# A change to a kernel

A Trainium2 kernel in raw Bass. Each change is traced through the code before it is run; then its result is given, and at the end why.

## The inputs

From the reference program:

~~~python
D_MODEL = 1024
BATCH = 1
SEQ = 512
DEPTH = 2
N_MIXERS = 2
N_A_LAYERS = (DEPTH + 1) // 2
N_B_LAYERS = DEPTH // 2
DIL_CONFIGS = ((128, 1), (512, 4), (2048, 16))
N_GROUPS = len(DIL_CONFIGS)
A_HEADS = 8
A_HEAD_DIM = 128
A_WIDTH = A_HEADS * A_HEAD_DIM
A_QKV_COLS = 3 * N_GROUPS * A_WIDTH
B_HEADS = 8
Q_LORA = 256
KV_LORA = 128
NOPE_DIM = 128
ROPE_DIM = 64
V_DIM = 128
QK_DIM = NOPE_DIM + ROPE_DIM
B_IN_COLS = Q_LORA + KV_LORA + ROPE_DIM
D_FF = 4 * D_MODEL
ROPE_THETA = 10000.0
EPS = 1e-6
Q_BLOCK = 128
NEG_FILL = -1e30
POOL_WINDOWS = (2, 4, 8, 16)
N_POOL_GROUPS = 4
POOL_GROUP_DIM = D_MODEL // 16
POOL_WIDTH = N_POOL_GROUPS * POOL_GROUP_DIM
HEAD_DIM = 64
N_Q_HEADS = D_MODEL // 128
N_KV_HEADS = 2
GROUP = N_Q_HEADS // N_KV_HEADS
Q_WIDTH = N_Q_HEADS * HEAD_DIM
KV_WIDTH = N_KV_HEADS * HEAD_DIM
WINDOW = 128
ROT_DIM = HEAD_DIM // 4
ROPE_THETA_2 = 500000.0
CONV_WIDTH = D_MODEL // 4
CONV_K = 3
N_BRANCHES = 3
FFN_K = 3
ALPHA = (2 * DEPTH) ** 0.25
def setup_inputs(seed=0):
    out = dict(first_inputs(seed))
    for name, value in second_inputs(seed + 1).items():
        if name != "x":
            out[name + "_2"] = value
    return out
def setup_inputs(seed=0):
    import zlib
    import numpy as np
    out = dict(_drawn_inputs(seed))
    spreads = {}
    factors = {'a_q_gain': 6.308,
     'a_k_gain': 5.762,
     'b_q_a_gain': 8.0,
     'b_kv_a_gain': 2.864,
     'b_q_gain': 8.0,
     'b_k_gain': 8.0,
     'pool_scale_2': 2.824,
     'attn_sinks_2': 59.568}
    for name, (base, spread) in spreads.items():
        noise = np.random.default_rng([zlib.crc32(name.encode()), seed]).standard_normal(out[name].shape)
        drawn = base * np.exp(spread * noise) if base else spread * noise
        out[name] = __import__('jax').numpy.asarray(drawn.astype(out[name].dtype))
    for name, factor in factors.items():
        out[name] = (out[name] * factor).astype(out[name].dtype)
    return out
~~~

## The kernel

This version passes the check below. Parts that the changes do not touch are left out, as marked.

~~~python
from contextlib import ExitStack, contextmanager
import numpy as np
import concourse.bass as bass
from concourse import mybir
F32 = mybir.dt.float32
F32R = mybir.dt.float32r
BF16 = mybir.dt.bfloat16
I32 = mybir.dt.int32
ALU = mybir.AluOpType
ACT = mybir.ActivationFunctionType
AX_X = mybir.AxisListType.X
P = 128
S = 512
D = 1024
KT = D // P
# ... lines 16 to 20 left out
NSQ = 4
# ... lines 22 to 25 left out
UP_SETS = D_FF2 // P // 2
# ... lines 27 to 30 left out
H_SCALE = 64.0 ** -0.5
# ... lines 32 to 34 left out
C_IDENT, C_ONES, C_MEAN, C_ROT, C_HALF, C_SWAP = (P * n for n in range(6))
# ... lines 36 to 38 left out
P_MIX, P_FFN, P_AQK, P_BQA, P_BKVA = 0, 16, 32, 38, 40
# ... lines 40 to 44 left out
N_LPAR = L_TAPS + 3 * 4 * UP_SETS
L_MIX = N_LPAR
N_LALL = N_LPAR + 2 * P
A_PAIR = dict(slab=18, group=6, sq=12, qk=12)
# ... lines 49 to 56 left out
H_PARTS = ((0, 3), (3, 2), (5, 2), (7, 4))
H_TWIST = {3: 2, 5: 2, 7: 2}
H_STEPS = 16
HALVES = (slice(0, 256), slice(256, 512))
GATE_LEAD = 10
# ... lines 62 to 68 stand in the diff
class Pos:
    def __init__(self, n, terms=()):
        self.n, self.terms = n, tuple(terms)
    def __add__(self, k):
        return Pos(self.n + k, self.terms)
    def inside(self, per, i):
        return Pos(self.n, self.terms + ((per, i),)) if per else self
    def times(self, k):
        return Pos(self.n * k, [(per * k, i) for per, i in self.terms])
    def value(self, k=0):
        v = self.n + k
        for per, i in self.terms:
            v = i * per + v
        return v
    def mod(self, m):
        assert all(per % m == 0 for per, _ in self.terms), (m, self.n)
        return self.n % m
# ... lines 86 to 88 left out
class Counts:
    NAMES = ("slab", "group", "split", "sq", "qk", "att", "ts", "hl", "ln", "up", "pre", "tw")
    def __init__(self):
        self.at = {name: Pos(0) for name in self.NAMES}
    def take(self, name, k=1):
        at = self.at[name]
        self.at[name] = at + k
        return at
    @contextmanager
    def stage(self, **adds):
        start = dict(self.at)
# ... lines 100 to 105 left out
    def loop(self, eng, runs, adds):
        start = dict(self.at)
# ... lines 108 to 125 left out
def add_waits(eng, sem, pos, k=0):
    if pos.terms or pos.n + k > 0:
        eng.wait_ge(sem, pos.value(k))
def block_program(nc, n_slabs, x_in, weights, consts, tables, masks_a, swaps_a, gains, table_h, layer_in, posn, out):
    with ExitStack() as ctx:
        def sb(name, shape, dt=F32):
            return ctx.enter_context(nc.sbuf_tensor(name, shape, dt))
        def sem(name):
            return ctx.enter_context(nc.semaphore(name))
        XT = sb("XT", [P, KT, S])
        HH = sb("HH", [P, KT, S], F32R)
# ... lines 137 to 144 left out
        lpar = sb("lpar", [P, N_LALL])
# ... lines 146 to 152 left out
        def tiles(at, n=1):
# ... lines 154 to 159 left out
        mean_w, rot_w = cst[:, C_MEAN:C_MEAN + P], cst[:, C_ROT:C_ROT + P]
# ... lines 161 to 164 left out
        sq = tiles3(7, NSQ)
# ... lines 166 to 231 left out
        XT4 = XT[:, :, :].rearrange("p (n k) s -> p n k s", k=2)
# ... lines 233 to 254 left out
        rsH, dsq = tiles(37), tiles(38)
        sq8 = tuple(tiles(at) for at in (20, 21, 22, 23, 21, 13, 14, 15))
        t1H, t2H = tiles(40), tiles(41)
        ps = ctx.enter_context(nc.psum_tensor("ps", [P, 8, S], F32))
        psf = ps[:, :, :].rearrange("p b s -> p (b s)")
# ... lines 260 to 269 left out
        split_src, split_hi, split_done = sem("split_src"), sem("split_hi"), sem("split_done")
        sq_ready, sq_used = sem("sq_ready"), sem("sq_used")
        sq_low, qk_kept, ones_ready = sem("sq_low"), sem("qk_kept"), sem("ones_ready")
        ts_ready = sem("ts_ready")
# ... lines 274 to 294 left out
        gx_sum, gx_hi, gx_done = sem("gx_sum"), sem("gx_hi"), sem("gx_done")
        vt_ready, vt_turned = sem("vt_ready"), sem("vt_turned")
        h_ready = sem("h_ready")
        ln_half, ln_mean, ln_x, ln_tile = sem("ln_half"), sem("ln_mean"), sem("ln_x"), sem("ln_tile")
        ln_rest, ln_off, ln_ms, ln_dsq = sem("ln_rest"), sem("ln_off"), sem("ln_ms"), sem("ln_dsq")
# ... lines 300 to 306 stand in the diff
        tw_first, tw_copied = sem("tw_first"), sem("tw_copied")
        up_sum, up_hi, up_done = sem("up_sum"), sem("up_hi"), sem("up_done")
        up_tap, up_a, up_gate = sem("up_tap"), sem("up_a"), sem("up_gate")
        y_ready, silu_ready = sem("y_ready"), sem("silu_ready")
        block = ctx.enter_context(nc.Block())
        def held(eng, sem):
            eng.sem_inc(sem, 1)
        def bank(g, n):
            return ps[:, 4 * g.mod(2) + n, :]
        def flat(g, at, n):
            base = 4 * S * g.mod(2) + at
            return psf[:, base:base + n]
        def h_bank(g, at):
            return (4 * g.mod(2) + at) % 8
        def h_scores(g, j, h, w):
            return ps[:, h_bank(g, 4 + j % 2), h * w:(h + 1) * w]
        def h_turned(g, at, n):
            base = h_bank(g, 6) * S + at
            return psf[:, base:base + n]
        def h_out(g):
# ... lines 327 to 341 left out
        def m_scores(j):
            return ps[:, (0, 4, 1)[j % 3], :]
        def tw_bank(g, n):
            return ps[:, 4 * g.mod(2) + n, :].rearrange("p (n t) -> p n t", t=256)
# ... lines 346 to 360 left out
        def m_out(j):
            return ps[:, 3 + 4 * (j % 2), 0:P]
        def wait_set_free(eng, g):
            eng.wait_ge(acc_free[g.mod(2)], g.div(2).times(FREE).value(FREE))
        def wait_taken(eng, g, parts=FREE):
            eng.wait_ge(acc_free[g.mod(2)], g.div(2).times(FREE).value(FREE + parts))
# ... lines 367 to 369 left out
        def _(sp):
            def x_piece(n):
                sp.dma_start(XT[:, 2 * n:2 * n + 2, :], x_in[:, 2 * n:2 * n + 2, :]).then_inc(x_load[n], 16)
# ... lines 373 to 394 left out
            for a, b in pieces:
                done += b - a
                sp.wait_ge(x_final, done)
                sp.dma_start(out[:, a:b, :], XT[:, a:b, :]).then_inc(out_done, 16)
# ... lines 399 to 412 left out
        def _(act):
# ... lines 414 to 417 left out
            def high_part(s, w=SLAB):
                n = s.mod(SLOTS)
                act.wait_ge(w_load[n], s.div(SLOTS).times(16).value(16))
# ... lines 421 to 423 left out
            def less_high_part(s, w=SLAB):
                n = s.mod(SLOTS)
                at = 256 if twisted(s) else 0
                act_f(wl[:, n, at:w], raw[:, n, at:w], ACT.Identity, scale=-1.0).then_inc(w_hi, 1)
# ... lines 428 to 443 left out
            def write_high(dst, src, s):
                act.wait_ge(split_src, s.value(1))
                act_f(dst, src, ACT.Copy).then_inc(split_hi, 1)
            def first_norm(gain):
                n, s, second = c.take("sq", KT), c.take("split", KT), c.take("split", KT)
# ... lines 449 to 454 left out
                def square(t):
                    act_f(sq_first[:, t, :], XT[:, t, :], ACT.Square).then_inc(sq_ready, 1)
# ... lines 457 to 485 left out
                act_f(rs_first, rs_first, ACT.Exp, scale=-0.5).then_inc(ts_ready, 1)
# ... lines 487 to 507 left out
            def gained_high(gain, t):
                act_f(HH[:, t, :], XT[:, t, :], ACT.Identity, scale=par[:, gain + t:gain + t + 1]).then_inc(split_hi, 1)
            def enter_first(gain):
                g, n = c.at["group"] + (-2), c.at["sq"]
                for t in range(4):
# ... lines 513 to 515 left out
                    act_f(sq[:, t, :], XT[:, t, :], ACT.Square).then_inc(sq_ready, 1)
            def enter_second(gain):
# ... lines 518 to 525 left out
                for t in range(4, KT):
                    act_f(sq_late[t - 4], XT[:, t, :], ACT.Square).then_inc(sq_ready, 1)
            def enter_scale():
                g = c.at["group"]
                act.wait_ge(sq_used, c.at["sq"].value(0))
                act_f(rsn, bank(g, 0), ACT.Ln, scale=1.0 / D, bias=cst[:, C_EPS6:C_EPS6 + 1])
                act.drain()
                act_f(rsn, rsn, ACT.Exp, scale=-0.5).then_inc(ts_ready, 1)
                c.take("ts")
            def a_squares(n, tiles_in, first):
                for t in (first, first + 1):
                    add_waits(act, sq_used, n, t - 1)
                    act_f(sq[:, t, :], tiles_in(t), ACT.Square)
                    act_f(sq_hi[:, t % 2, :], tiles_in(t), ACT.Square).then_inc(sq_ready, 1)
# ... lines 540 to 551 left out
            def a_rms(g, n, q, first):
# ... lines 553 to 558 left out
                for t in (first, first + 1):
                    act_f(rs[:, t, :], rs[:, t, :], ACT.Exp, scale=-0.5).then_inc(rs_ready, 1)
# ... lines 561 to 574 left out
            def a_gaps(pair):
                act.wait_ge(ap_g, pair + 1)
                act_f(st_exp, st_gap, ACT.Exp).then_inc(ap_w, 1)
# ... lines 578 to 598 left out
            def a_pair(pair, before, second):
# ... lines 600 to 611 left out
                act_f(vA[:, :, :], ps[:, 4 * g.mod(2):4 * g.mod(2) + 4, :], ACT.Copy).then_inc(acc_free[g.mod(2)], FREE)
# ... lines 613 to 630 left out
            def twist_square(k, i, sp):
# ... lines 632 to 636 left out
                act_f(MH[:, 2 * i:2 * i + 2, :], tw_out, ACT.Square).then_inc(split_hi, 2)
# ... lines 638 to 649 left out
            def ffn(between, layer):
                s0, k0 = c.at["slab"], c.take("tw", 12).n
                def first_quarter():
                    for half in range(2):
                        g, last = set_of(4, *((enter_scale, 3) if half == 0 else ()))
                        s = c.take("split", 4)
                        for t in range(4):
# ... lines 657 to 662 left out
                            act_f(MH[:, 4 * half + t, :], relu[:, t % 2, :], ACT.Square).then_inc(split_hi, 1)
# ... lines 664 to 698 left out
            second = first_norm(P_MIX)
# ... lines 700 to 717 left out
            for t, width in enumerate((256, 128)):
# ... lines 719 to 722 left out
                act_f(rs[:, t, :], rs[:, t, :], ACT.Exp, scale=-0.5).then_inc(lat_rs, 1)
# ... lines 724 to 735 left out
            def m_gained(b, n, first, pair, gain):
                return act_f(m_in[pair % 2][:, first:first + n, :], ps[:, b:b + n, :], ACT.Identity,
                             scale=par[:, gain:gain + 1])
            def m_query_high(b, pair, h):
                act_f(q_hi[pair % 2][h], ps[:, b, :], ACT.Identity, scale=par[:, P_BQK:P_BQK + 1]).then_inc(mn_hi, 1)
            def m_key_high(b, pair, h):
                act_f(k_hi[pair % 2][h], ps[:, b, :], ACT.Copy).then_inc(mn_hi, 1)
            def m_values(b, pair):
                return act_f(vM2[pair % 2][:, :, :], ps[:, b:b + 2, :].rearrange("p b (t s) -> p (b t) s", s=256), ACT.Copy)
            def m_key_scale(b, pair):
# ... lines 746 to 751 left out
                act_f(dst, dst, ACT.Exp, scale=-0.5).then_inc(mp_rs, 1)
            def m_query_scale(b, pair):
# ... lines 754 to 759 left out
                act_f(dst, dst, ACT.Exp, scale=-0.5).then_inc(mp_rs, 1)
# ... lines 761 to 820 left out
            def m_copy(j):
                act.wait_ge(att_t, (a + j).value(1))
                act_f(pTM[:, j % 2, :], ps[:, 2, :], ACT.Copy).then_inc(att_c, 1)
            def m_exp(j):
                act.wait_ge(att_m, (a + j).value(1))
                act_f(smM[j % 3], smM[j % 3], ACT.Exp, scale=q_scale(j), bias=col[:, 2 + j % 2:3 + j % 2],
# ... lines 827 to 830 left out
            def m_exps(j):
# ... lines 832 to 837 left out
                for k, at in enumerate((2, 4, 6)):
# ... lines 839 to 846 left out
            def copy_high(s, first, g):
                for t in range(4):
                    wait_taken(act, g, t + 1)
                    act_f(HH[:, first + t, :], XT[:, first + t, :], ACT.Copy).then_inc(split_hi, 1)
# ... lines 851 to 854 left out
            act.wait_ge(ang_ready, 1)
            act_f(sinH, ang, ACT.Sin)
            act_f(cosH, red, ACT.Sin).then_inc(trig_ready, 1)
            def closing(nslab, beta, end=False):
# ... lines 859 to 865 stand in the diff
                    if t == 4 and not end:
                        high_parts(s + 1, nslab - 3)
                    if t == 7 and not end:
                        high_part(s + (nslab - 2))
# ... lines 870 to 874 left out
                        wait_taken(act, g, t - 3)
                    act_f(sq8[t], XT[:, t, :], ACT.Square).then_inc(sq_ready, 1)
                first, second = HALVES
                act.wait_ge(ln_last, ln.value(1))
# ... lines 879 to 898 stand in the diff
                    if t == 0 and not end:
                        act_f(HH[:, 0, second], XT[:, 0, second], ACT.Identity, bias=bias).then_inc(split_hi, 1)
                        less_high_part(s + (nslab - 2))
                        continue
                    if end:
                        act_f(XT[:, t, :], XT[:, t, :], ACT.Identity, bias=bias).then_inc(x_final, 1)
                        continue
                    act_f(HH[:, t, :], XT[:, t, :], ACT.Identity, bias=bias).then_inc(split_hi, 1)
# ... lines 907 to 940 left out
            def up_twisted(first, sets, more):
# ... lines 942 to 946 left out
                for i in range(2 * sets):
# ... lines 948 to 950 left out
                    for t in range(2):
                        tap = L_TAPS + 4 * (2 * UP_SETS + first + i // 2) + 2 * t + i % 2
                        act_f(up_y[:, t, :], up_out[:, t, :], ACT.Identity, scale=lpar[:, tap:tap + 1])\
# ... lines 954 to 1022 left out
            for layer in turns(c, DEPTH2, H_LAYER):
                hl = c.take("hl")
                g, last = set_of(4, done=2 if layer else 0)
                act.wait_ge(h_ready, hl.value(1))
                act.dma_start(lpar[:, :], layer_in[layer]).then_inc(layer_load, 16)
# ... lines 1028 to 1038 left out
                def values_out():
                    act.wait_ge(vt_turned, hl.value(1))
# ... lines 1041 to 1065 left out
                act.wait_ge(layer_load, hl.times(16).value(16))
                for t in range(2):
                    act.wait_ge(mix_done, hl.times(2).value(t + 1))
# ... lines 1069 to 1083 left out
                def exp_heads(j, a):
# ... lines 1085 to 1088 left out
                    for h in range(2):
                        op = act_f(smH[:, j % 3, h * w:(h + 1) * w], smH[:, j % 3, h * w:(h + 1) * w], ACT.Exp,
                                   scale=H_SCALE, bias=col[:, b + 16 + h:b + 17 + h],
# ... lines 1092 to 1098 left out
                def high(j):
                    act.wait_ge(att_o, (a + j).value(1))
                    at = slice((j % 4) * P, (j % 4 + 1) * P)
                    if j >= 4:
                        act.wait_ge(low_done, hl.times(H_STEPS).value(j - 3))
# ... lines 1104 to 1109 left out
                for i in range(H_STEPS + 3):
# ... lines 1111 to 1130 left out
                    for n, at in ((1, 5), (2, 10)):
                        if i == at:
                            act.wait_ge(w_load[(s + (SLOTS + n)).mod(SLOTS)], (s + (SLOTS + n)).div(SLOTS).times(16).value(16))
# ... lines 1134 to 1175 left out
        def _(pe):
            c = Counts()
            mm = nc.tensor.matmul
            def wait_low(s):
                slot, turns = s.mod(SLOTS), s.div(SLOTS)
                if slot >= FIRST_LOW:
                    pe.wait_ge(w_lo[slot], turns.times(16).value(16))
                elif turns.terms or turns.n:
                    pe.wait_ge(w_lo[slot], turns.times(16).value(0))
# ... lines 1185 to 1203 left out
            def features(nslab, xh, xl, ready, first=0, n_tiles=4, width=512, per_slab=2, between=None, at=1, inside=None,
                         high_ready=None, each_bank=False):
                n_k = nslab * per_slab
                def body(g, slot, k, kt):
                    if 0 < kt < 4 and high_ready is not None:
                        high_ready(1, kt)
                        for t in range(n_tiles):
                            at = k * width + t * P
                            for w in (wh, wl):
                                mm(bank(g, t), w[:, slot, at:at + P], xh[:, first + kt, :], start=False, stop=False,
                                   skip_group_check=True)
                        ready(kt)
                        for t in range(n_tiles):
                            at = k * width + t * P
                            op = mm(bank(g, t), wh[:, slot, at:at + P], xl[:, first + kt, :], start=False, stop=False,
                                    skip_group_check=True)
                        return op
                    if kt == 0 and high_ready is not None:
# ... lines 1222 to 1228 left out
                        for t in range(n_tiles):
                            mm(bank(g, t), wh[:, slot, t * P:(t + 1) * P], xl[:, first, :], start=False, stop=False,
                               skip_group_check=True)
                        return None
                    ready(kt)
                    for t in range(n_tiles):
                        if each_bank and kt == 0:
                            pe.wait_ge(acc_free[g.mod(2)], g.div(2).times(FREE).value(t + 1))
                        at = k * width + t * P
                        for w, x in ((wh, xh), (wh, xl), (wl, xh)):
                            op = mm(bank(g, t), w[:, slot, at:at + P], x[:, first + kt, :],
                                    start=(kt == 0 and w is wh and x is xh), stop=(kt == n_k - 1 and w is wl),
                                    skip_group_check=high_ready is not None)
# ... lines 1242 to 1261 left out
            def keep_clock(g, k):
                for _ in range(k):
                    mm(bank(g, 3), ones, cst[:, 0:S], start=True, stop=True)
# ... lines 1265 to 1273 left out
            def scale_read():
                pe.wait_ge(ts_ready, c.at["ts"].value(0))
# ... lines 1276 to 1518 left out
            mm(ps[:, 2, :], swap_w, m_in[0][:, 2, :], start=True, stop=True).then_inc(mp_turned, 1)
# ... lines 1520 to 1525 left out
            def m_score(j):
                pair, h, r = j // M_PER, j // 4 % 2, slice((j % 4) * P, (j % 4 + 1) * P)
# ... lines 1528 to 1545 left out
            def m_transpose(j):
# ... lines 1547 to 1549 left out
                for b in range(4):
                    op = nc.tensor.transpose(ps[:, 2, b * P:(b + 1) * P], smM[j % 3][:, b * P:(b + 1) * P], ident)
# ... lines 1552 to 1597 left out
            pe.wait_ge(mp_low, M_STEPS)
            features(4, MH, ML, nothing)
            features(4, MH, ML, nothing)
            ffn(1)
            c.take("split", KT)
# ... lines 1603 to 1609 stand in the diff
                    for k in range(2):
                        kt, at = 2 * j + k, k * 512 + t * P
                        for w, x in ((wh, xh), (wh, xl), (wl, xh)):
                            op = mm(bank(g, t), w[:, slot, at:at + P], x[:, kt, :],
                                    start=(kt == 0 and w is wh and x is xh), stop=(kt == n_k - 1 and w is wl))
                    return op
                wait_set_free(pe, g)
                for j in range(nslab - 2):
# ... lines 1618 to 1621 left out
                    if j == 0:
                        wait_set_free(pe, gl)
                        pe.wait_ge(ln_half, ln.value(1))
                        mm(bank(gl, 0), half_w, t1H, start=True, stop=True).then_inc(ln_mean, 1)
                for t in range(4):
# ... lines 1627 to 1629 left out
                        op = products(j, t)
                        if t == 3:
                            op.then_inc(w_used, 1)
                    if t < 3:
                        op.then_inc(ln_tile, 1)
                pe.wait_ge(ln_rest, ln.value(1))
# ... lines 1636 to 1642 stand in the diff
                for k, b in enumerate((2, 0)):
                    pe.wait_ge(ln_sum, ln.times(2).value(k + 1))
                    mm(bank(gl, b)[:, HALVES[k]], mean_w, sq8[KT - 1][:, HALVES[k]], start=True, stop=True)\
                        .then_inc(ln_ms, 1)
                if end:
                    kept = (bank(g, 0), bank(g, 1), bank(g, 2), bank(g, 3), bank(gl, 3))
                    for dst, t in zip(kept, END_ORDER[3:]):
                        mm(dst, ident, XT[:, t, :], start=True, stop=False)
                    pe.wait_ge(off_ready, 1)
                    for dst in kept:
                        mm(dst, ident, t2H, start=False, stop=True).then_inc(centred, 1)
                else:
                    keep_clock(gl, 2)
                return c.take("split", KT)
            def high_of(s, ln=None):
                def wait(half, kt=0):
                    if half == 0 and ln is not None:
                        pe.wait_ge(hi_half, ln.value(1))
                    else:
                        pe.wait_ge(split_hi, (s + kt).value(1))
                return wait
            def down_pair(ready):
                g, s = c.take("group", 2), c.take("slab", 4)
                for j in range(2):
                    for half in range(2):
# ... lines 1668 to 1671 left out
                        for k in range(2):
                            kt = 2 * j + k
                            ready(kt)
                            for t in range(4):
                                at = k * 512 + t * P
                                for w, x in ((wh, MH), (wh, ML), (wl, MH)):
                                    op = mm(bank(g + half, t), w[:, slot, at:at + P], x[:, kt, :],
                                            start=(kt == 0 and w is wh and x is MH), stop=(kt == 3 and w is wl),
                                            skip_group_check=True)
                        op.then_inc(w_used, 1)
            def up_part(first, sets, ready, high_ready=None):
                s = c.at["split"]
                n_twist = H_TWIST.get(first, 0)
                if n_twist:
                    at = c.at["tw"].n - 24
                    if at % (2 * H_SUMS) == 0:
                        pe.wait_ge(up_done, 4 * (at // (2 * H_SUMS)) + 4)
# ... lines 1689 to 1699 left out
                if first != H_PARTS[-1][0]:
                    features(sets, MH, ML, nothing)
            for layer in turns(c, DEPTH2, H_LAYER):
                hl = c.take("hl")
                entered = c.at["split"] + (-KT)
                features(4, HH, HL, split_ready(entered),
                         high_ready=high_of(entered, c.at["ln"] + (-1) if layer else None))
                def rotate(g, first, n, at=0):
                    for t in range(at, at + n):
                        pe.wait_ge(kq_ready, hl.times(5).value(first + t + 1))
                        mm(bank(g, t), rot_w, qh[:, (first + t + 4) % 5, :], start=True, stop=True).then_inc(rot_done, 1)
                def turn_values(g):
                    pe.wait_ge(vt_ready, hl.value(1))
# ... lines 1713 to 1727 left out
                a = c.take("att", H_STEPS)
# ... lines 1729 to 1740 left out
                def mix():
                    g = c.take("group")
                    wait_set_free(pe, g)
                    pe.wait_ge(layer_load, hl.times(16).value(16))
                    for t in range(2):
                        pe.wait_ge(pool_ready, hl.times(2).value(t + 1))
                        mm(bank(g, t), lpar[:, L_MIX + t * P:L_MIX + (t + 1) * P], pooled[:, t, :], start=True, stop=True)\
                            .then_inc(mix_done, 1)
                def score(j):
                    t, n = j // 4, j % 4
                    keys = slice(0, P) if n == 0 else slice((n - 1) * P, (n + 1) * P)
                    w = P if n == 0 else 2 * P
                    if j == 0:
                        pe.wait_ge(qh_done, hl.times(5).value(5))
                        pe.wait_ge(mix_taken, hl.times(2).value(2))
# ... lines 1756 to 1770 left out
                def output(j):
# ... lines 1772 to 1774 left out
                    if j > 0:
                        pe.wait_ge(att_out, hl.times(H_STEPS).value(j))
# ... lines 1777 to 1815 left out
        def _(dve):
            c = Counts()
            v = nc.vector
            def split(count, make, buf, dst, own=False):
                s = c.take("split", count)
                add_waits(dve, split_done, s, 0)
                for t in range(count + 1):
                    if t < count:
                        if t >= NHF:
                            dve.wait_ge(split_done, (s + t).value(1 - NHF))
                        make(t, buf[:, t % NHF, :]).then_inc(split_src, 1)
# ... lines 1827 to 1832 left out
            def a_lows(n, first):
                for t in (first, first + 1):
                    dve.wait_ge(sq_ready, (n + t).value(1))
                    v.tensor_tensor(sq_lo[:, t % 2, :], sq[:, t, :], sq_hi[:, t % 2, :], ALU.subtract).then_inc(sq_low, 1)
            def first_norm(gain):
                n, s, second = c.take("sq", KT), c.take("split", KT), c.at["split"]
                g = c.take("group") + 1
                c.take("pre")
                dve.sem_inc(split_src, KT)
# ... lines 1842 to 1868 left out
                dve.wait_ge(ts_ready, c.take("ts").value(1))
                scaled = lambda first: lambda t, tile: v.scalar_tensor_tensor(
# ... lines 1871 to 1892 left out
            def enter_second(gain):
                s, n = c.take("split", KT), c.take("sq", KT)
                c.take("pre", 2)
                dve.sem_inc(split_src, KT)
# ... lines 1897 to 1904 left out
                v.tensor_tensor(sq[:, 0, :], sq[:, 0, :], sq_late[0], ALU.add).then_inc(pre_ready, 1)
            def scale_ready():
                dve.wait_ge(ts_ready, c.take("ts").value(1))
# ... lines 1908 to 2031 left out
            def twist_raw(k, s):
                n = s.mod(SLOTS)
                for m in range(2):
                    dve.wait_ge(w_load[n + m], s.div(SLOTS).times(16).value(16))
# ... lines 2036 to 2047 left out
            def gate_raw(u, s):
                n, (t, _, _) = s.mod(SLOTS), unit(u)
                dve.wait_ge(w_load[n], s.div(SLOTS).times(16).value(16))
# ... lines 2051 to 2139 left out
            def ffn(after_first, layer):
                k0, s0 = c.take("tw", 12).n, c.at["slab"]
                def twist_quarter(q):
                    k, sp = k0 + 4 * (q - 1), c.take("split", 8)
                    s = c.at["slab"]
                    dve.sem_inc(split_src, 8)
# ... lines 2146 to 2153 left out
                def first_quarter():
                    for half in range(2):
# ... lines 2156 to 2160 left out
                        dve.sem_inc(split_src, 4)
# ... lines 2162 to 2313 left out
            def m_query_low(b, pair, h):
                dve.wait_ge(mn_hi, 4 * (pair - M_SPLIT) + 1 + h)
                v.scalar_tensor_tensor(out=q_lo[pair % 2][h], in0=ps[:, b, :], scalar=par[:, P_BQK:P_BQK + 1],
                                       in1=q_hi[pair % 2][h], op0=ALU.mult, op1=ALU.subtract).then_inc(mn_low, 1)
            def m_key_low(b, pair, h):
                dve.wait_ge(mn_hi, 4 * (pair - M_SPLIT) + 3 + h)
                v.tensor_tensor(k_lo[pair % 2][h], ps[:, b, :], k_hi[pair % 2][h], ALU.subtract).then_inc(mn_low, 1)
            def m_top(j):
# ... lines 2322 to 2326 left out
                v.tensor_tensor_reduce(out=smM[j % 3], in0=m_scores(j), in1=rs_k[pair % 2][:, h, :], scale=B_SCALE, scalar=NEG,
# ... lines 2328 to 2337 left out
            def m_low(j):
                dve.wait_ge(att_h, (a + j).value(1))
                at = slice((j % 4) * P, (j % 4 + 1) * P)
# ... lines 2341 to 2347 left out
            def reduced(dst, shift):
                v.tensor_scalar(t1H, dst, 1.0 / TWO_PI, 0.25 * shift, ALU.mult, ALU.add)
                dve.drain()
                v.tensor_scalar(t1H, t1H, ROUND, ROUND, ALU.add, ALU.subtract)
                dve.drain()
                for part in (6.28125, 0.0019350051879882812, 3.0199157663446332e-07):
                    v.scalar_tensor_tensor(out=dst, in0=t1H, scalar=-part, in1=dst, op0=ALU.mult, op1=ALU.add)
# ... lines 2355 to 2361 left out
            v.tensor_copy(t2H, posf.bitcast(I32))
            dve.drain()
            v.tensor_scalar(ang, t2H, cst[:, C_FREQ:C_FREQ + 1], None, ALU.mult)
            v.tensor_scalar(red, t2H, cst[:, C_FREQ:C_FREQ + 1], None, ALU.mult)
# ... lines 2366 to 2369 left out
            def copy_low(s, first):
                for t in range(4):
                    dve.wait_ge(split_hi, (s + t).value(first + 1))
                    v.tensor_tensor(HL[:, first + t, :], XT[:, first + t, :], HH[:, first + t, :], ALU.subtract)\
# ... lines 2374 to 2376 left out
            c.take("split", KT)
            copy_low(stream, 4)
            dve.sem_inc(split_src, KT)
            dve.wait_ge(trig_ready, 1)
            v.tensor_scalar(cosH, cosH, cst[:, C_ISROT:C_ISROT + 1], cst[:, C_NOTROT:C_NOTROT + 1], ALU.mult, ALU.add)
# ... lines 2382 to 2388 stand in the diff
                dve.drain()
                add(t1H, x[0], x[1])
                add(t2H, x[2], x[3])
                dve.drain()
                add(t1H, t1H, t2H).then_inc(ln_half, 1)
                dve.wait_ge(ln_mean, ln.value(1))
                for t in range(4):
                    v.tensor_tensor(x[t], x[t], bank(gl, 0), ALU.subtract).then_inc(ln_x, 1)
                for t in range(4, KT):
                    if scale is None:
                        v.tensor_tensor(x[t], x[t], bank(gl, 0), ALU.subtract)
                    else:
                        v.scalar_tensor_tensor(out=x[t], in0=x[t], scalar=scale, in1=bank(gl, 0),
# ... lines 2402 to 2408 left out
                for t in range(4, KT):
                    if t == KT - 1:
                        break
                    dve.wait_ge(ln_tile, ln.times(3).value(t - 3))
                    add(x[t], bank(g, t - 4), x[t]).then_inc(acc_free[g.mod(2)], 1)
                    if t > 4:
                        dve.drain()
                        op = add(t1H, x[4], x[5]) if t == 5 else add(t1H, t1H, x[t])
# ... lines 2417 to 2421 left out
                first, second = HALVES
                wait_used(dve, s + (nslab - 1))
                add(x[KT - 1][:, first], bank(g, 3)[:, first], x[KT - 1][:, first]).then_inc(ln_last, 1)
                add(x[KT - 1][:, second], bank(g, 3)[:, second], x[KT - 1][:, second]).then_inc(acc_free[g.mod(2)], 1)
                dve.wait_ge(sq_half, ln.value(1))
# ... lines 2427 to 2436 stand in the diff
                                                  scalar=lpar[:, gamma + t:gamma + t + 1],
                                                  in1=rsH[:, at], op0=ALU.mult, op1=ALU.mult)
                p = c.take("split", KT)
                def low(t):
                    dve.wait_ge(split_hi, (p + t).value(1))
                    v.scalar_tensor_tensor(out=HL[:, t, :], in0=x[t], scalar=lpar[:, beta + t:beta + t + 1],
# ... lines 2443 to 2462 stand in the diff
                            dve.wait_ge(centred, t + 1 - 2)
                        scaled(END_ORDER[t + 1] if end else t + 1).then_inc(split_src, 1)
                    if t + 2 < (3 if end else KT):
                        op = off(t + 2)
                        if t + 3 == KT:
                            op.then_inc(acc_free[gl.mod(2)], FREE)
                    if not end:
                        low(t)
                    dve.drain()
                if end:
                    return
                for t in range(KT):
                    bias = lpar[:, beta + t:beta + t + 1]
                    v.tensor_scalar(x[t], x[t], bias, None, ALU.add).then_inc(x_final, 1)
            def up_input_sums(n):
                x11, x21, x12, x22 = (XT[:, odd:KT:2, at].rearrange("p (a b) t -> p a b t", b=2)
                                      for odd in range(2) for at in HALVES)
# ... lines 2480 to 2490 left out
            def up_twisted(first, sets, more):
# ... lines 2492 to 2495 left out
                for i in range(2 * sets):
# ... lines 2497 to 2503 left out
                    for t in range(2):
                        dve.wait_ge(up_tap, 2 * (k + i - 24) + t + 1)
                        for w in (1, 0):
                            at = L_TAPS + 4 * (w * UP_SETS + first + i // 2) + 2 * t + i % 2
# ... lines 2508 to 2510 left out
                            v.scalar_tensor_tensor(out=y, in0=up_out[:, t, 0:S - 2 + w], scalar=lpar[:, at:at + 1], in1=y,
# ... lines 2512 to 2518 left out
                    v.tensor_tensor(up_hf, up_silu, up_y[:, 1, :], ALU.mult).then_inc(split_src, 1)
# ... lines 2520 to 2522 left out
            def down_before_twist(sets, scale):
                k, s = c.at["tw"].n, c.at["slab"] + 2 * sets
                twist_raw(k, s)
                residual(sets, 0, scale)
# ... lines 2527 to 2529 left out
                residual(sets, 1, scale)
                twist_raw(k + 2, s + 4)
            def up_part(first, sets):
# ... lines 2533 to 2545 left out
                for k in range(n_twist, sets):
# ... lines 2547 to 2549 left out
                    def tap(w, t):
                        at = L_TAPS + 4 * (w * UP_SETS + first + k) + t
                        return lpar[:, at:at + 1]
                    for w in (1, 0):
                        for t in range(4):
                            if w:
                                dve.wait_ge(y_ready, n.times(4).value(t + 1))
# ... lines 2557 to 2562 left out
                    def make(t, tile):
                        dve.wait_ge(silu_ready, n.times(2).value(t + 1))
# ... lines 2565 to 2574 left out
            for layer in turns(c, DEPTH2, H_LAYER):
                hl, hl_slab = c.take("hl"), c.at["slab"]
# ... lines 2577 to 2603 left out
                def rope(t):
                    g, n = (gq, t + 1) if t < 4 else (gkv, 0)
                    dve.wait_ge(rot_done, hl.times(5).value(n + 1))
                    v.tensor_tensor(t1H, qh[:, t, :], cosH, ALU.mult)
                    v.tensor_tensor(t2H, bank(g, t % 4), sinH, ALU.mult).then_inc(acc_free[g.mod(2)], 1)
# ... lines 2609 to 2637 left out
                dve.wait_ge(layer_load, hl.times(16).value(16))
# ... lines 2639 to 2651 left out
                dve.sem_inc(split_src, 2)
# ... lines 2653 to 2656 left out
                def gated():
                    for t in range(2):
                        v.tensor_tensor(hfH[:, t, :], gb[:, t, :], cy[:, t, :], ALU.mult).then_inc(split_src, 1)
# ... lines 2660 to 2717 left out
                for half in range(2):
                    for b, k in enumerate((1, 2, 1)):
# ... lines 2720 to 2738 left out
                        else:
                            dve.wait_ge(gate_ready, hl.times(4).value(4))
# ... lines 2741 to 2748 left out
                        for t in range(5):
# ... lines 2750 to 2752 left out
                            if t >= 1:
                                m = mg[:, half * 4 + t - 1, :]
                                op = v.tensor_tensor(m, m, sg[:, t - 1, :], ALU.add)
                                if b == 2:
                                    op.then_inc(split_src, 1)
# ... lines 2758 to 2836 left out
        for first, sets in H_PARTS:
# ... lines 2838 to 2922 left out
        for at, name in ((L_LN1G, "ln1_g_2"), (L_LN1B, "ln1_b_2"), (L_LN2G, "ln2_g_2"), (L_LN2B, "ln2_b_2")):
# ... lines 2924 to 2956 left out
~~~

## The check

Each version is built for the chip and then run in the instruction-level simulator with its race detector on. The run must end, and the outputs must be finite and agree with the reference within bounds. A version can fail by a data race, a semaphore race, a deadlock, NaN or inf, wrong values, a read of memory that it has not written, or a refusal by the build. The simulator fills memory that was never written with NaN and refuses most reads of bytes that still belong to an earlier tile. The race detector takes semaphore waits and drains, with what follows from them, as order. Queue order serves between TensorE's matmuls and transposes, except in the row-tile case below; on another engine it does not order a compute instruction's write after an earlier compute instruction's read, whatever the distance. It also counts as data races, when nothing orders them, two engines on one PSUM bank and 32-partition quadrant, reads included; two matmuls from different row tiles of one tiling mode into one bank and quadrant; and two Pool instructions in which different Q7 cores both read or both write the same 16 partitions, the cores being counted from each operand's start partition. A wait on an engine's compute instruction covers its earlier compute instructions. Most reads of SBUF or PSUM bytes last written under another tensor's name are refused, padding included.

## Change 1, to the kernel above

~~~diff
--- before.py
+++ after.py
@@ -62,7 +62,7 @@
 END_ORDER = (0, 1, 2, 4, 5, 6, 7, 3)
 H_SUMS = sum(H_TWIST.values())
 H_GATES = ((0, 2), (1, 0), (1, 1), (1, 2))
-H_LAYER = dict(slab=120, group=32 + 2 * len(H_PARTS) + H_SUMS + len(H_GATES) + 1, split=4 + 8 + 8 + 2 * UP_SETS + 8, att=16, hl=1, sq=16, ln=2, ts=2,
+H_LAYER = dict(slab=120, group=32 + 2 * len(H_PARTS) + H_SUMS + len(H_GATES) + 1, split=4 + 8 + 8 + 2 * UP_SETS + 8, att=16, hl=1, sq=16, ln=2,
                up=UP_SETS - H_SUMS, tw=2 * H_SUMS)
 def paired(first):
     return first in H_TWIST and first != H_PARTS[-1][0]
@@ -300,7 +300,7 @@
         ln_var, x_final = sem("ln_var"), sem("x_final")
         ln_last, ln_sum, sq_half = sem("ln_last"), sem("ln_sum"), sem("sq_half")
         off_ready, centred = sem("off_ready"), sem("centred")
-        rs_half, src_half, hi_half = sem("rs_half"), sem("src_half"), sem("hi_half")
+        rs_half, hi_half = sem("rs_half"), sem("hi_half")
         dve_held, pe_held = sem("dve_held"), sem("pe_held")
         xs_ready, xs_sum, xs_hi, xs_done = sem("xs_ready"), sem("xs_sum"), sem("xs_hi"), sem("xs_done")
         raw_taken, tw_hi, tw_low, tw_sum = sem("raw_taken"), sem("tw_hi"), sem("tw_low"), sem("tw_sum")
@@ -859,7 +859,6 @@
                 g, s, gl = c.take("group"), c.take("slab", nslab) + SLOTS, c.take("group")
                 n, ln = c.take("sq", KT), c.take("ln")
                 x0 = ln.times(4)
-                c.take("ts")
                 if not end:
                     high_parts(s, 1)
                 for t in range(KT):
@@ -879,20 +878,17 @@
                 act_f(sq8[KT - 1][:, first], XT[:, KT - 1, first], ACT.Square).then_inc(sq_half, 1)
                 wait_taken(act, g)
                 act_f(sq8[KT - 1][:, second], XT[:, KT - 1, second], ACT.Square).then_inc(sq_ready, 1)
-                act.wait_ge(ln_off, ln.value(1))
-                act_f(dsq, bank(gl, 1), ACT.Square).then_inc(ln_dsq, 1)
+                for k, at in enumerate(HALVES):
+                    act.wait_ge(ln_off, ln.times(2).value(k + 1))
+                    act_f(dsq[:, at], bank(gl, 1)[:, at], ACT.Square).then_inc(ln_dsq, 1)
                 if end:
                     act_f(t2H, bank(gl, 1), ACT.Copy, scale=-1.0).then_inc(off_ready, 1)
                 for k, at in enumerate(HALVES):
                     act.wait_ge(ln_var, ln.times(2).value(k + 1))
                     act_f(rsH[:, at], rsH[:, at], ACT.Ln, bias=cst[:, C_EPS5:C_EPS5 + 1])
                     act.drain()
-                    act_f(rsH[:, at], rsH[:, at], ACT.Exp, scale=-0.5).then_inc(ts_ready if k else rs_half, 1)
+                    act_f(rsH[:, at], rsH[:, at], ACT.Exp, scale=-0.5).then_inc(rs_half, 1)
                 p = c.take("split", KT)
-                if not end:
-                    act.wait_ge(src_half, ln.value(1))
-                    act_f(HH[:, 0, first], XT[:, 0, first], ACT.Identity, bias=lpar[:, beta:beta + 1])\
-                        .then_inc(hi_half, 1)
                 for k, t in enumerate(END_ORDER if end else range(KT)):
                     act.wait_ge(split_src, (p + k).value(1))
                     bias = lpar[:, beta + t:beta + t + 1]
@@ -1603,7 +1599,6 @@
             def closing(nslab, xh, xl, end=False):
                 g, s, gl = c.take("group"), c.take("slab", nslab), c.take("group")
                 ln, n = c.take("ln"), c.take("sq", KT)
-                c.take("ts")
                 n_k = 2 * nslab
                 def products(j, t):
                     slot = (s + j).mod(SLOTS)
@@ -1636,7 +1631,8 @@
                 first, second = HALVES
                 mm(bank(gl, 1), mean_w, t1H, start=True, stop=False, skip_group_check=True)
                 pe.wait_ge(ln_last, ln.value(1))
-                mm(bank(gl, 1)[:, first], mean_w, XT[:, KT - 1, first], start=False, stop=False, skip_group_check=True)
+                mm(bank(gl, 1)[:, first], mean_w, XT[:, KT - 1, first], start=False, stop=True,
+                   skip_group_check=True).then_inc(ln_off, 1)
                 wait_taken(pe, g)
                 mm(bank(gl, 1)[:, second], mean_w, XT[:, KT - 1, second], start=False, stop=True,
                    skip_group_check=True).then_inc(ln_off, 1)
@@ -2382,7 +2378,7 @@
             dve.drain().then_inc(h_ready, 1)
             def closing(nslab, scale, gamma, beta, end=False):
                 g, s, gl = c.take("group"), c.take("slab", nslab), c.take("group")
-                ln, ts, n = c.take("ln"), c.take("ts"), c.take("sq", KT)
+                ln, n = c.take("ln"), c.take("sq", KT)
                 x = [XT[:, t, :] for t in range(KT)]
                 def add(dst, a, b):
                     return v.tensor_tensor(dst, a, b, ALU.add)
@@ -2427,10 +2423,8 @@
                 add(sq8[KT - 1][:, first], sq8[0][:, first], sq8[KT - 1][:, first]).then_inc(ln_sum, 1)
                 dve.wait_ge(sq_ready, n.value(KT))
                 add(sq8[KT - 1][:, second], sq8[0][:, second], sq8[KT - 1][:, second]).then_inc(ln_sum, 1)
-                def off(t):
-                    if end:
-                        return v.tensor_tensor(x[t], x[t], t2H, ALU.add)
-                    return v.tensor_tensor(x[t], x[t], bank(gl, 1), ALU.subtract)
+                def off(t, at=slice(0, S)):
+                    return v.tensor_tensor(x[t][:, at], x[t][:, at], bank(gl, 1)[:, at], ALU.subtract)
                 def scaled(t, at=slice(0, S)):
                     source = (bank(g, t - 4) if t >= 4 else bank(gl, 3)) if end and t >= 3 else x[t]
                     return v.scalar_tensor_tensor(out=x[t][:, at], in0=source[:, at],
@@ -2443,20 +2437,21 @@
                                            in1=HH[:, t, :], op0=ALU.add, op1=ALU.subtract).then_inc(split_done, 1)
                 def variance(k, b):
                     at = HALVES[k]
+                    dve.wait_ge(ln_dsq, ln.times(2).value(k + 1))
+                    off(0, at)
                     dve.wait_ge(ln_ms, ln.times(2).value(k + 1))
                     v.tensor_tensor(rsH[:, at], bank(gl, b)[:, at], dsq[:, at], ALU.subtract).then_inc(ln_var, 1)
-                dve.wait_ge(ln_dsq, ln.value(1))
                 variance(0, 2)
-                if end:
-                    dve.wait_ge(off_ready, 1)
-                off(0)
                 variance(1, 0)
+                dve.wait_ge(rs_half, ln.times(2).value(1))
+                scaled(0, first)
+                if not end:
+                    dve.drain()
+                    v.tensor_scalar(HH[:, 0, first], x[0][:, first], lpar[:, beta:beta + 1], None, ALU.add).then_inc(hi_half, 1)
+                dve.wait_ge(rs_half, ln.times(2).value(2))
+                scaled(0, second).then_inc(split_src, 1)
                 off(1)
                 dve.drain()
-                dve.wait_ge(rs_half, ln.value(1))
-                scaled(0, first).then_inc(src_half, 1)
-                dve.wait_ge(ts_ready, ts.value(1))
-                scaled(0, second).then_inc(split_src, 1)
                 for t in range(KT):
                     if t + 1 < KT:
                         if end and t + 1 >= 3:
~~~

### Trace

1. The hunks, in order.
- `H_LAYER` loses `ts=2`.
- The semaphore `src_half` is removed.
- ACT `closing` drops `c.take("ts")`.
- ACT squares `bank(gl, 1)` into `dsq` in two halves, each behind `ln_off` at `ln.times(2).value(k + 1)` and each incrementing `ln_dsq`. Both `Exp` halves now increment `rs_half`. The ACT write of `HH[:, 0, first]` goes, with its wait on `src_half` and its `hi_half` increment.
- PE `closing` drops `c.take("ts")`.
- The PE matmul into `bank(gl, 1)[:, first]` gets `stop=True` and a new `ln_off` increment.
- DVE `closing` drops `ts`.
- `off` takes a column slice and always reads `bank(gl, 1)` instead of `t2H`.
- `variance` waits on `ln_dsq` and runs `off(0, at)`. The `off_ready` wait goes, `rs_half` is waited twice, DVE writes `HH[:, 0, first]` and increments `hi_half`, and `off(1)` moves later.

2. Counts. Does every doubled semaphore agree with its waits? Each `closing` call takes one `ln`; call m gives these values.
- `ln_off`: two PE increments per call. ACT waits for 1 and 2 at m=0, 3 and 4 at m=1, 7 and 8 at m=3 (`ln=2` per layer).
- `ln_dsq`: two ACT increments, and DVE waits for the same values.
- `rs_half`: two ACT increments, and DVE waits for `value(1)` and `value(2)` of `ln.times(2)`.
- `hi_half`: still one increment per call that is not `end`, now from DVE. PE waits for `ln.value(1)`.
- `ts`: the three engines each drop one take per call, and ACT drops its `ts_ready` increment. Two calls per layer match the removed `ts=2`.

Each of these semaphores has a single incrementing engine in the printed lines. The counts agree.

3. Cycles. ACT runs `dsq` first, `dsq` second, then waits on `ln_var` 1. DVE needs `ln_dsq` 1 and `ln_ms` 1 before `ln_var` 1. PE gives `ln_ms` after `ln_sum`, which DVE gave earlier. The second `ln_off` needs `wait_taken(pe, g)`, met by DVE's `add(x[KT - 1][:, second], ...)`, also earlier. No wait points back at a later instruction, so there is no deadlock here.

4. The accumulation flags. The first matmul writes all 512 columns with `start=True`; the next two add to disjoint halves with `start=False`. The Trainium skill, "PSUM — Partial Sum Buffer", states that `last_mm` behaves like no flag and leaves the written-bits set. So `stop=True` on the first half changes no value.

5. ACT against PE on `bank(gl, 1)`. `bank` is `ps[:, 4 * g.mod(2) + n, :]`, and `ps` is `[P, 8, S]` in F32. One `n` is 512 × 4 = 2048 bytes, a whole bank (1 or 5). `HALVES` are columns 0:256 and 256:512 of that same bank, on all four quadrants.

PE order for call m:
- matmul A over the full bank,
- `pe.wait_ge(ln_last, ...)`,
- matmul B into `[:, first]`, bringing `ln_off` to 2m+1,
- `wait_taken(pe, g)`,
- matmul C into `[:, second]`, bringing `ln_off` to 2m+2.

At k=0 ACT waits for `ln_off` ≥ 2m+1 and runs `act_f(dsq[:, at], bank(gl, 1)[:, at], ACT.Square)` on columns 0:256. Is that read ordered with matmul C?

6. C before the read? The direct wait covers B only. ACT's nearest earlier waits are `ln_last` and `wait_taken(act, g)` on `acc_free[g.mod(2)]`. The printed increments of both are DVE adds. DVE's waits before them are `ln_tile` and `wait_used`. The latter's definition is left out; the printed `w_used` increments come from `products`, issued before A. C itself waits for the last `acc_free` increment, so that increment cannot follow C. Nothing places C ahead of the read.

7. The read before C? Between B and C, PE has the single wait `wait_taken(pe, g)`. It is met by `add(x[KT - 1][:, second], bank(g, 3)[:, second], ...)`, which DVE issues before it ever waits on `ln_dsq`. PE has no printed wait on `ln_dsq` or on any ACT semaphore in that span. The read and C are therefore unordered in both directions.

Before the change there was one `ln_off` increment, on C, and the ACT read came after it. The same skill page states that two engines on one bank and quadrant collide even at disjoint columns, and that guarding must go by bank and not by address. The check counts this as a data race. It occurs at m=0 and at every later call.

8. ACT against DVE on the same bank. `variance(0, 2)` waits for `ln_dsq` ≥ 2m+1 and runs `off(0, first)`, which reads `bank(gl, 1)[:, 0:256]`. ACT's k=1 square reads `bank(gl, 1)[:, 256:512]` behind `ln_off` ≥ 2m+2 only. ACT's next wait on DVE is `ln_var`, which comes after that square. Two engines read one bank with no order between them, and the check includes reads. `off(0, first)` is also unordered with C, since `ln_dsq` 2m+1 follows only B. These are two further conflicts in every call.

9. The `end` call. ACT's `act_f(t2H, bank(gl, 1), ACT.Copy, scale=-1.0)` reads the bank after the second `ln_dsq` increment. DVE no longer waits on `off_ready`, and `off(0, second)` reads the same bank behind `ln_dsq` alone. That read is unordered with the copy, a fourth conflict, met only in the last call. The values are unchanged, since x − bank equals x + `t2H`.

10. `off(0, at)` followed by `scaled(0, at)` on DVE, with the old drain gone from between them. `scaled(0, first)` waits on `rs_half` 2m+1, which ACT gives after `ln_var` 2m+1. That increment is on a DVE compute instruction issued after `off(0, first)`, and a wait on an engine's compute instruction covers its earlier compute instructions. The second half closes the same way at 2m+2.

11. The new DVE write of `HH[:, 0, first]`. `dve.drain()` stands between `scaled(0, first)` and this write. Earlier PE reads of `HH` are covered through `ln_ms`. ACT still writes only `HH[:, 0, second]` at t=0. `low(0)` reads `HH[:, 0, :]` after `off(1)` and `dve.drain()`, which orders the write. `HH` is F32R. The Trainium skill does not say whether a VectorE `tensor_scalar` may write that type or rounds as ScalarE does. `low` subtracts whatever `HH` holds, so the sum of high and low parts is preserved. The build question stays open but is not shown to fail.

12. `off(1)` then `scaled(1)`: the moved `dve.drain()` directly follows `off(1)`, so that pair is in order.

13. Weighing. The counts and wait chains hold, so neither a deadlock nor a semaphore race is expected, and the values look unchanged. The first fault met is the ACT read of the first half of `bank(gl, 1)` against matmul C into the second half, unordered on every schedule from the first `closing`. The conflicts of step 8 follow in the same call, and the one in step 9 comes last. A build refusal of the F32R output would come earlier but is unsupported by the printed lines. The run is expected to fail with a PSUM bank conflict.

Verdict before the run: it fails with a data race (chance of passing: 4 in 100).

### Result

The version failed with a data race.

~~~text
PsumBankConflict: PSUM bank conflict (core 0): Activation READ(ps) and the earlier PE WRITE(ps) both use PSUM bank 1, partitions 0-31, and nothing orders them: the earlier instruction is PE instruction #9228 and engine Activation is only synchronized with PE instructions through #9227.
Prior Instruction I-15976 :  PE Matmult wait:S[acc_free1]>=200 out=[dt.float32@ps_set+768:[[4096, 128], [1, 256]]] in=[dt.float32@XT_set+3840:[[4096, 128], [1, 256]], dt.float32@cst_set+256:[[774, 128], [1, 128]]] start_tensor_calc=False stop_tensor_calc=True tile_size=(128, 128) tile_position=(0, 0)  update:S[ln_off]++1
Current Instruction I-4028 : ACT Activation wait:S[ln_off]>=1 out=[dt.float32@arena_set+19456:[[22784, 128], [1, 256]]] in=[dt.float32@ps_set+512:[[4096, 128], [1, 256]], 0, 1, 0] func=ActivationFunctionType.Square  update:S[ln_dsq]++1
~~~

## Trying a fix

Steps 5 to 7 found it: Activation, waiting `ln_off`>=1, is ordered only through PE #9227, while matmul C, PE #9228, writes columns 256:512 of bank 1. ACT must wait for C; DVE's `off` must follow the reads of steps 8 and 9.

~~~diff
--- before.py
+++ after.py
@@ -879,6 +879,6 @@
                 wait_taken(act, g)
                 act_f(sq8[KT - 1][:, second], XT[:, KT - 1, second], ACT.Square).then_inc(sq_ready, 1)
+                act.wait_ge(ln_off, ln.value(1))
                 for k, at in enumerate(HALVES):
-                    act.wait_ge(ln_off, ln.times(2).value(k + 1))
                     act_f(dsq[:, at], bank(gl, 1)[:, at], ACT.Square).then_inc(ln_dsq, 1)
                 if end:
@@ -1632,6 +1632,5 @@
                 mm(bank(gl, 1), mean_w, t1H, start=True, stop=False, skip_group_check=True)
                 pe.wait_ge(ln_last, ln.value(1))
-                mm(bank(gl, 1)[:, first], mean_w, XT[:, KT - 1, first], start=False, stop=True,
-                   skip_group_check=True).then_inc(ln_off, 1)
+                mm(bank(gl, 1)[:, first], mean_w, XT[:, KT - 1, first], start=False, stop=False, skip_group_check=True)
                 wait_taken(pe, g)
                 mm(bank(gl, 1)[:, second], mean_w, XT[:, KT - 1, second], start=False, stop=True,
@@ -2439,9 +2438,13 @@
                     at = HALVES[k]
                     dve.wait_ge(ln_dsq, ln.times(2).value(k + 1))
-                    off(0, at)
                     dve.wait_ge(ln_ms, ln.times(2).value(k + 1))
                     v.tensor_tensor(rsH[:, at], bank(gl, b)[:, at], dsq[:, at], ALU.subtract).then_inc(ln_var, 1)
                 variance(0, 2)
+                dve.wait_ge(ln_dsq, ln.times(2).value(2))
+                if end:
+                    dve.wait_ge(off_ready, 1)
+                off(0)
                 variance(1, 0)
+                dve.drain()
                 dve.wait_ge(rs_half, ln.times(2).value(1))
                 scaled(0, first)
~~~

`ln_off` again rises once per call, on C, so both ACT squares follow every PE write. DVE reads the bank only after the second square, and in the `end` call after the `t2H` copy. The first `variance` still needs only its half of `dsq`. Since `ln_var` 1 no longer covers `off(0)`, the added drain orders it before `scaled`. The remaining risk is the new DVE write of `HH`, whose surroundings are partly left out. Chance of passing: 85 in 100.

The patched version passed the check.

The run confirms that the reported conflict is gone and that no other shows in the simulator; the patched version was not run on a chip. The patch cures the fault and keeps the two-half squares and DVE's `HH` write. It gives up the first square beside matmul C and the per-half `off`. "ACT must wait for C" is too strict: either order serves, so C could instead wait for the first square, and neither wait is needed if the halves lie in separate banks. No run tested one hunk alone.

## Why change 1 failed

The deciding rule is in the Trainium skill, "PSUM — Partial Sum Buffer": two engines may not use one bank and quadrant without order, even at disjoint columns. Before the change, `ln_off` had one increment, on the second-half matmul, so ScalarE's read followed all three matmuls into the bank.

That page reports a collision error and mostly wrong reads on trn2 when such accesses overlap in time, so a chip is exposed too (not run).

The trace in hindsight. Steps 5 to 7 decided it, naming the reported pair, the bank and the first call.

Step 6 has at least two false statements, none of which affects its finding. "The printed increments of both are DVE adds": `acc_free` is also incremented by ScalarE's `vA` copy, by the multiply in `rope` and by `off`. "The printed `w_used` increments come from `products`": `down_pair` prints one too. Its list of DVE's waits also leaves out the printed wait on `ln_mean`, which a matmul issued before A meets. Step 6 also rested on the left-out `wait_used` and on lines 870 to 874 of ACT's `closing`, which are left out.

Step 11's doubt is settled: the failing version built with the VectorE write to the F32R `HH`, and the patched version keeps it and passes. The conflicts of steps 8 and 9 follow from the code, but no message shows them; the patched version orders those reads too.

To carry over. When a change splits a PSUM result into column halves and signals after the first, check whether both halves share a bank and quadrant. If they do, the early reader needs order with the later matmul and with readers on other engines, or the halves need separate banks.
